# A change to a kernel

A Trainium2 kernel in raw Bass. Each change is traced through the code before it is run; then its result is given, and at the end why.

## The inputs

From the reference program:

~~~python
D_MODEL = 1024
BATCH = 1
SEQ = 128
DEPTH = 2
DEC_BATCH = 1
DEC_SEQ = 256
PAST_LEN = 128
GRID_W = 64
MOD_CHUNKS = 6
EPS = 1e-6
POOL_WIDTH = D_MODEL // 2
POOL_GROUPS = 4
POOL_GROUP_W = POOL_WIDTH // POOL_GROUPS
POOL_WINDOWS = (2, 4, 8, 16)
N_Q_HEADS = 8
N_KV_HEADS = 2
GQA_GROUP = N_Q_HEADS // N_KV_HEADS
HEAD_DIM = 64
ATTN_WIDTH = N_Q_HEADS * HEAD_DIM
KV_WIDTH = N_KV_HEADS * HEAD_DIM
WINDOW = 128
BLOCK = 128
ROPE_BASE = 10000.0
ATTN_SCALE = HEAD_DIM ** -0.5
SSD_HEADS = 16
SSD_HEADDIM = 64
SSD_INNER = SSD_HEADS * SSD_HEADDIM
SSD_GROUPS = 2
HEADS_PER_GROUP = SSD_HEADS // SSD_GROUPS
D_STATE = 128
CONV_W = 5
CHUNK = 128
CONV_CH = SSD_INNER + 2 * SSD_GROUPS * D_STATE
N_BRANCH = 3
D_FF = 4 * D_MODEL
IN_SIZES = (POOL_WIDTH, ATTN_WIDTH, KV_WIDTH, KV_WIDTH, SSD_INNER, CONV_CH, 2 * SSD_HEADS, N_BRANCH * D_MODEL)
IN_COLS = sum(IN_SIZES)
kernel_name = "hybrid_pool_swa_ssd_prefix_dit_step"
~~~

The reference program's inputs, by name, type and shape:

~~~text
x_prompt: float32 [1, 128, 1024]
x_sample: float32 [1, 256, 1024]
cache_k: float32 [1, 2, 128, 2, 64]
cache_v: float32 [1, 2, 128, 2, 64]
state_ssd: float32 [1, 2, 2, 16, 64, 128]
c: float32 [1, 1024]
c_ctx: float32 [1024]
w_mod: float32 [2, 1024, 6144]
b_mod: float32 [2, 6144]
norm1_g: float32 [2, 1024]
norm2_g: float32 [2, 1024]
w_in: float32 [2, 1024, 6944]
pool_w: float32 [2, 4, 128, 128]
pool_scale: float32 [2, 512]
w_pool_o: float32 [2, 512, 1024]
q_norm_g: float32 [2, 64]
k_norm_g: float32 [2, 64]
attn_sink: float32 [2, 8]
w_attn_o: float32 [2, 512, 1024]
conv_w: float32 [2, 5, 1536]
conv_b: float32 [2, 1536]
dt_bias: float32 [2, 2, 16]
a_log: float32 [2, 2, 16]
d_skip: float32 [2, 16]
ssd_norm_g: float32 [2, 1024]
w_ssd_o: float32 [2, 1024, 1024]
w_out: float32 [2, 1024, 1024]
w_mlp1: float32 [2, 1024, 4096]
w_mlp2: float32 [2, 4096, 1024]
~~~

## The kernel

This version passes the check below. Parts that the changes do not touch are left out, as marked.

~~~python
from contextlib import ExitStack
import numpy as np
import concourse.bass as bass
from concourse import mybir
F32 = mybir.dt.float32
F32R = mybir.dt.float32r
ALU = mybir.AluOpType
ACT = mybir.ActivationFunctionType
AX_X = mybir.AxisListType.X
P = 128
D = 1024
KT = D // P
DEPTH = 2
CTX = 128
LAT = 256
T = CTX + LAT
# ... lines 17 to 31 left out
C_DT = C_XBC + 1536
C_GATE = C_DT + 2 * SH
KVD_COLS = 256 + 2 * SH
WINDOWS = (2, 4, 8, 16)
CONV_W = 5
CPW = 2 + CTX + 2 + LAT + 2
CVW = CTX + 2 + LAT
PPW = 8 + CTX + 8 + LAT + 8
SEG = ((0, CTX), (CTX, T))
# ... lines 41 to 47 stand in the diff
NEXT_MOD = {6 * n + 5: range(MOD_GAP + 4 * n, MOD_GAP + 4 * n + 4) for n in range(10)}
def unit_order():
    def run(l, name, n, first=0):
        return [(l, name, i) for i in range(first, first + n)]
    out = []
    for l in range(DEPTH):
        out += run(0, "mod1", 16) if l == 0 else run(l, "mod2", MOD_GAP, 32 - MOD_GAP)
        out += run(l, "kvd", 4) + run(l, "q", 4)
        for u in run(l, "xbc", 12) + run(l, "pool", 4):
            out += [u] + [(0, "mod2", n) for n in FIRST_MOD2.get(u[1:], ()) if l == 0]
        fill = [u for name, n in POOL_FILL for u in run(l, name, n)]
        for i in range(12):
            out.append(fill[i])
            out += [(0, "mod2", n) for n in FIRST_MOD2.get(("round", i), ()) if l == 0]
        for name, n in SSD_FILL:
            out += run(l, name, n)
        out += run(l, "z", 8) + run(l, "gsb", 4) + run(l, "so", 8) + run(l, "wo", 8)
        mods = run(l + 1, "mod1", 16) + run(l + 1, "mod2", 32 - MOD_GAP) if l + 1 < DEPTH else []
        out += mods[0:MOD_GAP]
        for i in range(64):
            out += run(l, "mlp", 1, i) + [mods[n] for n in NEXT_MOD.get(i, ()) if mods]
# ... lines 69 to 74 stand in the diff
_loads = [0] * RAW
for _n, (_l, _name, _i) in enumerate(ORDER):
    STEP_ENDS.append((STEP_ENDS[-1] if _n else 0) + STEPS_OF.get(_name, 2))
    _loads[_n % RAW] += 32 if _name == "kvd" else 16
    LOADS.append(_loads[_n % RAW])
    if _name[0:3] != "mod":
        SPLIT.append(_n)
SPLIT_AT = {u: n for n, u in enumerate(SPLIT)}
def tile_banks():
# ... lines 84 to 92 left out
    for l, name, i in ORDER:
# ... lines 94 to 101 left out
        elif name == "z":
# ... lines 103 to 105 left out
        elif name[0:3] == "mod":
            if l == 0 and i == 0:
                claim((l, name, 0), (3,))
        elif name in ("poa", "pob", "aoa", "aob"):
            for m in range(2):
                claim((l, name, 2 * i + m), free)
        elif i % 2 == 0:
# ... lines 113 to 123 left out
for _name, _n in (("ident", P), ("upper", P), ("lower", P), ("ones", P), ("mask1", P), ("mask2", P),
# ... lines 125 to 128 left out
def constants():
# ... lines 130 to 137 left out
    put("ones", np.ones((P, P), np.float32))
# ... lines 139 to 165 left out
def backbone_step(nc, consts, x_prompt, x_sample, cache_k, cache_v, state_ssd, c, c_ctx, w_mod, b_mod, norm1_g,
# ... lines 167 to 189 left out
    with ExitStack() as ctx:
# ... lines 191 to 195 left out
        def sem(name):
            return ctx.enter_context(nc.semaphore(name))
# ... lines 198 to 210 left out
        arena_g = sb("arena_g", [P, 4 * T + KT * T])
# ... lines 212 to 220 left out
        tb = sb("tb", [P, 4, 392])
        rows_a = sb("rows_a", [100, P])
        rows_b = sb("rows_b", [48, P])
        pcols = sb("pcol", [P, DEPTH, 148])
# ... lines 225 to 227 left out
        modcs = sb("modc", [P, DEPTH, 48, 2])
        coefs = sb("coef", [P, DEPTH, 2, KT, 2])
# ... lines 230 to 235 left out
        y_ps = ctx.enter_context(nc.psum_tensor("y_ps", [P, 2, 512], F32))
        aux = y_ps[:, 1, :]
        ybank = y_ps[:, 0, :]
# ... lines 239 to 241 left out
        ident, upper, lower, ones = const("ident"), const("upper"), const("lower"), const("ones")
# ... lines 243 to 249 left out
        qkT_at = (seg_ps[:, 0, :], seg_ps[:, 1, :], ybank, aux, seg_ps[:, 0, :])
        crow = arena_s[0:16, 0:P]
        modrow = arena_s[:, 4096 + 4 * PPW:4096 + 4 * PPW + 512]
        gate = [arena_g[:, k * T:(k + 1) * T] for k in range(4)]
        merged = arena_g[:, 4 * T:].rearrange("p (k t) -> p k t", k=KT)
        val = arena_g[:, 0:TT * P].rearrange("p (t n) -> p t n", t=TT)
        qk = arena_g[:, TT * P:TT * P + 1920].rearrange("p (t n) -> p t n", t=TT)
        rtmp = arena_g[:, 2304:4224].rearrange("p (t n) -> p t n", t=TT)
# ... lines 258 to 260 left out
        st = arena_s[:, 4096:6144].rearrange("p (d n) -> p d n", d=4)
        stage = arena_s[:, 6144:7680].rearrange("p (d n) -> p d n", d=3)
        qT = arena_s[:, 0:1536].rearrange("p (h t) -> p h t", h=4)
        kT = arena_s[:, 1536:2560].rearrange("p (h t) -> p h t", h=2)
        prob = arena_s[:, 2560:3328].rearrange("p (h t) -> p h t", h=2)
        kdup = arena_s[:, 2560:3584].rearrange("p (n c) -> p n c", n=4)
        probT = arena_s[:, 3328:4096].rearrange("p (h t) -> p h t", h=2)
        pu = arena_s[:, 4096:4096 + 4 * PPW].rearrange("p (g t) -> p g t", g=4)
        pwin = arena_s[:, 4096 + 4 * PPW:4096 + 6 * PPW].rearrange("p (g t) -> p g t", g=2)
# ... lines 270 to 275 stand in the diff
        adt_slots = tb[:].rearrange("p a b -> p (a b)")[:, 0:6 * P]
        acs_part = tb[:].rearrange("p a b -> p (a b)")[:, 0:6 * P]
        log_slots = tb[:].rearrange("p a b -> p (a b)")[:, 6 * P:12 * P]
        spread = blo_low[:].rearrange("p k t -> p (k t)")[:, 0:8 * P].rearrange("p (b h i) -> p b h i", b=2, h=4)
        ytmp = tb[:].rearrange("p a b -> p (a b)")[:, 0:512]
        def columns(l):
            pcol = pcols[:, l, :]
            return (pcol[:, 0:60].rearrange("p (w j) -> p w j", w=CONV_W), pcol[:, 60:72], pcol[:, 72:80], pcol[:, 80:88],
                    pcol[:, 88:92], pcol[:, 92:100], pcol[:, 100:148])
# ... lines 285 to 289 left out
        den, rden, ysum, yrs = small[:, 16:18], small[:, 18:20], small[:, 20:23], small[:, 24:27]
        ssq = small[:, 32:62]
        rsq = small[:, 64:94]
        hbias = small[:, 96:100].rearrange("p (n v) -> p n v", v=2)
        raw_loaded = [sem(f"raw_loaded{i}") for i in range(RAW)]
        hi_ready, lo_ready, gemm_step = sem("hi_ready"), sem("lo_ready"), sem("gemm_step")
        const_loaded, x_loaded, param_loaded, column_loaded = (sem("const_loaded"), sem("x_loaded"), sem("param_loaded"),
                                                               sem("column_loaded"))
        tri_ready, ctrans, csil_ready, c4_ready = (sem("tri_ready"), sem("ctrans"), sem("csil_ready"),
# ... lines 299 to 305 stand in the diff
        qkv_ready, qksq_ready, qkn_ready, qkrot_half, qkrot_ready = (sem("qkv_ready"), sem("qksq_ready"),
                                                         sem("qkn_ready"), sem("qkrot_half"), sem("qkrot_ready"))
        qkT_done, qkT_ready = sem("qkT_done"), sem("qkT_ready")
        scores_ready, nbias_ready, probs_exp, sexp_ready, probs_ready = (sem("scores_ready"), sem("nbias_ready"),
                                                            sem("probs_exp"), sem("sexp_ready"), sem("probs_ready"))
        sadd_ready = sem("sadd_ready")
        pT_done, pT_ready, pv_done, attn_hi, attn_ready = (sem("pT_done"), sem("pT_ready"), sem("pv_done"),
                                                           sem("attn_hi"), sem("attn_ready"))
        cpad_ready, conv_ready, silu_ready, xtm_done, xtm_ready = (sem("cpad_ready"), sem("conv_ready"),
# ... lines 315 to 324 left out
        st_ready, stT_ready = sem("st_ready"), sem("stT_ready")
# ... lines 326 to 328 left out
        state_loaded, state_staged, state_out = sem("state_loaded"), sem("state_staged"), sem("state_out")
# ... lines 330 to 375 left out
        def _(sp):
# ... lines 377 to 422 left out
            for l in range(DEPTH):
# ... lines 424 to 450 left out
                def load_states(g):
                    for e in range(2):
                        a = (l * 2 + e) * 1024 + g * 512
                        sp.dma_start(stage[:, 1 + e, :].rearrange("p (k n) -> p k n", k=4),
                                     state_r[a:a + 512, :].rearrange("(k p) n -> p k n", p=P)).then_inc(state_loaded, 16)
                def store_states(g):
                    for e in range(2):
                        sp.wait_ge(state_staged, (l * 2 + g) * 2 + e + 1)
                        a = (l * 2 + e) * 1024 + g * 512
                        sp.dma_start(new_state_r[a:a + 512, :].rearrange("(k p) n -> p k n", p=P),
                                     stage[:, 1 + e, :].rearrange("p (k n) -> p k n", k=4)).then_inc(state_out, 16)
# ... lines 462 to 491 left out
                if l + 1 < DEPTH:
# ... lines 493 to 505 left out
            sp.wait_ge(state_out, DEPTH * 64)
            sp.wait_ge(kv_out, DEPTH * 32)
# ... lines 508 to 512 left out
        def _(pe):
# ... lines 514 to 526 left out
            for l in range(DEPTH):
# ... lines 528 to 558 left out
                def gemm_mod(of, name, i):
                    n, kq = i // 4, i % 4
                    u = UNIT[of, name, i]
                    pe.wait_ge(raw_loaded[u % RAW], LOADS[u])
                    if of:
                        dst = seg_ps[:, name == "mod2", :]
                    else:
                        dst = (claim((of, name, 0)) if i == 0 else bank[BANKS[of, name, 0][0]])[:]
# ... lines 567 to 573 left out
                def mod_columns(of, part):
                    n, at = ((4, 384), (8, 416))[part]
                    pe.wait_ge(modrow_ready, of * 2 + part + 1)
                    for j in range(4):
                        ins = nc.tensor.matmul(aux[:, at + 2 * n * j:at + 2 * n * (j + 1)], modrow[:, tm_cols(j)],
                                               comb[:, 0:2 * n], start=True, stop=True, skip_group_check=True)
                    ins.then_inc(modcol_done, 1)
                def row_transposes(of):
                    pe.wait_ge(column_loaded, (of + 1) * 7 * 16)
# ... lines 583 to 592 stand in the diff
                        gemm_mod(0, "mod1", i)
                    for k in range(KT):
                        stats(0, 0, (k,))
                        gemm_mod(0, "mod1", 4 + k)
                    for i in range(12, 16):
                        gemm_mod(0, "mod1", i)
                    mod_columns(0, 0)
                else:
                    for i in range(32 - MOD_GAP, 32):
# ... lines 602 to 612 left out
                def x_transposes(j):
# ... lines 614 to 616 left out
                    src = tb[:, 2 + j % 2, 0:CVW] if j < 8 else bc_cm[:, j - 8, :]
# ... lines 618 to 670 left out
                def pv(i):
# ... lines 672 to 675 left out
                    for n, v in enumerate(vals):
                        for h in range(2):
                            ins = nc.tensor.matmul(ybank[64 * h:64 * h + 64, 384:512], v, probT[:, h, tm_cols(n)],
# ... lines 679 to 689 left out
                def fill(n=1):
                    for _ in range(n):
                        name, i = fillers[filled[0]]
                        filled[0] += 1
                        if name in GATES:
                            gemm_cm(name, i, ahi, alo, 4 * (i % 2), i % 2 == 0, i % 2 == 1)
                            continue
                        if name == "poa" and i == 0:
                            pe.wait_ge(pmix_ready, l * 4 + 4)
                        if name == "aoa" and i == 0:
                            pe.wait_ge(attn_ready, l * 12 + 12)
                        gemm_cm(name, i, bhi, blo, 4 if name[0] == "a" else 0, True, True)
# ... lines 702 to 728 left out
                ins = nc.tensor.matmul(aux[:, 96:192], ones, adt, start=True, stop=True, skip_group_check=True)
# ... lines 730 to 742 left out
                def ydiag(g, t):
                    pe.wait_ge(w_ready, (l * 2 + g) * 3 + t + 1)
                    if t or g:
                        pe.wait_ge(y_free, (l * 2 + g) * 3 + t)
                    for h in range(HG):
                        ins = nc.tensor.matmul(ybank[:, h * 64:h * 64 + 64], ew[:, (g + t) % 2, h, :],
                                               xbuf[:, t, (g * HG + h) * 64:(g * HG + h) * 64 + 64], start=h == 0, stop=h == 7,
                                               skip_group_check=True)
                    ins.then_inc(ydiag_done, 1)
                for g in range(2):
# ... lines 753 to 762 left out
                    def yoff(n, t, e, s):
                        single(g, n)
                        a, b = CV[t]
                        nc.tensor.matmul(aux, bc_cm[:, 2 + g, a:b], st[:, s, :], start=True, stop=True).then_inc(aux_done, 1)
                    slot = SSD_SLOTS[g]
# ... lines 768 to 776 left out
                    pe.wait_ge(state_loaded, (l * 2 + g + 1) * 32)
                    transposes4(1, stage[:, 1])
                    seg(g, 1)
                    fill(slot[1])
                    transposes4(2, stage[:, 2])
                    seg(g, 2)
                    fill(slot[2])
                    ydiag(g, 0)
                    state_sum(3, 2)
# ... lines 786 to 814 stand in the diff
                for i in range(4):
                    gemm_cm("gsb", i, ahi, alo, 4 * (i % 2), i % 2 == 0, i % 2 == 1)
                pe.wait_ge(yn_ready, l * TT + TT)
                pe.wait_ge(seg_taken, (l + 1) * 12)
                pe.wait_ge(aux_free, (l + 1) * 26)
                spare = (seg_ps[:, 0, :], seg_ps[:, 1, :], ybank, aux)
                for k in range(KT):
                    if k >= 4:
                        pe.wait_ge(ssd_ready, l * KT + k - 3)
                    for t in range(TT):
                        ins = nc.tensor.transpose(spare[k % 4][:, tm_cols(t)], xbuf[:, t, tm_cols(k)], ident)
                    ins.then_inc(ytrans, 1)
                for b in range(4):
                    for kh in range(2):
                        if b == 0:
                            pe.wait_ge(ssd_ready, l * KT + 4 * kh + 4)
                        gemm_cm("so", 2 * b + kh, ahi, alo, 4 * kh, kh == 0, kh == 1)
                for b in range(4):
                    for kh in range(2):
# ... lines 834 to 841 stand in the diff
                    for name, i in later[0:MOD_GAP]:
                        gemm_mod(l + 1, name, i)
                hx, lx = ([t[:, k, :] for k in range(KT)] for t in (ahi_all, alo_all))
                for q in range(4):
                    for j in range(16):
                        kh = j % 2
                        if j < 8:
                            if j < 2 and q == 0:
                                pe.wait_ge(h_ready, l * 2 * KT + KT + 4 * kh + 4)
                            gemm_cm("mlp", 16 * q + j, hx, lx, 4 * kh, kh == 0, kh == 1, T + 2)
                            if j == 0 and q == 0:
                                stats(l, 1, (6, 7))
                        else:
                            if j < 10:
                                pe.wait_ge(hid_ready, (l * 4 + q) * KT + 4 * kh + 4)
                            gemm_cm("mlp", 16 * q + j, bhi, blo, 4 * kh, kh == 0, kh == 1)
                        for n in NEXT_MOD.get(16 * q + j, ()) if later else ():
                            gemm_mod(l + 1, *later[n])
                        if l + 1 < DEPTH and (q, j) == (0, 3):
# ... lines 861 to 868 stand in the diff
            for k in range(KT):
                if k >= 4:
                    pe.wait_ge(out_staged, k - 3)
                for t in range(TT):
                    ins = nc.tensor.transpose(bank[k % 4][:, tm_cols(t)], xT[:, k, tm_cols(t)], ident)
                ins.then_inc(ytm_done, 1)
        @block.scalar
        def _(act):
# ... lines 877 to 898 left out
            for l in range(DEPTH):
                convw, convb, n1col, n2col, pscol, ssdcol, bmcol = columns(l)
                def ahead(name, i):
                    weights_to(split_end(l, name, i))
                def done(name, i, m=None, of=l):
                    act.wait_ge(gemm_step, step_end(of, name, i, m))
                def squares(of, norm, k):
                    if norm == 0:
# ... lines 907 to 914 stand in the diff
                        act.wait_ge(t_ready, l * KT + k + 1)
                        for v, (a, b) in enumerate(SEG):
                            ins = nc.scalar.activation(ahi[k][:, a:b], tb[:, 2 + k % 2, a:b], ACT.Identity,
                                                       bias=modcs[:, l, k, v:v + 1], scale=coefs[:, l, 0, k, v:v + 1])
                        ins.then_inc(h_hi, 1)
                def scaled_hi(k):
                    for v, (a, b) in enumerate(SEG):
                        ins = nc.scalar.activation(ahi[k][:, a:b], xT[:, k, a:b], ACT.Copy, scale=coefs[:, l, 1, k, v:v + 1])
                    ins.then_inc(h_hi, 1)
                def mod_rows(of, part):
                    name = ("mod1", "mod2")[part]
                    done(name, (15, 31)[part], of=of)
                    if of == 0 and part == 1:
                        act.wait_ge(pooled_ready, 4)
                    if of * 2 + part:
                        act.wait_ge(modcol_done, of * 2 + part)
                    src = seg_ps[:, part, :] if of else bank[BANKS[of, name, 0][0]][:]
                    nc.scalar.copy(modrow, src).then_inc(modrow_ready, 1)
                def column_copy(of):
# ... lines 934 to 940 stand in the diff
                    squares(0, 0, 1)
                    column_copy(0)
                    for k in range(2, KT):
                        squares(0, 0, k)
                root(0, tb[:, 0, 0:T])
                if l == 0:
                    mod_rows(0, 0)
                for kq in range(4):
# ... lines 949 to 973 left out
                def conv_out(b):
                    for j in (2 * b, 2 * b + 1):
                        act.wait_ge(conv_ready, l * 12 + j + 1)
                        dst = tb[:, 2 + j % 2, 0:CVW] if j < 8 else bc_cm[:, j - 8, :]
                        nc.scalar.activation(dst, tb[:, 2 + j % 2, 0:CVW], ACT.Silu).then_inc(silu_ready, 1)
# ... lines 979 to 1031 left out
                def attn_round(i):
                    t, hp = i // 4, i % 4
                    act.wait_ge(pv_done, l * 12 + i + 1)
                    nc.scalar.copy(bhi[4 + hp][:, tm_cols(t)], ybank[:, 384:512]).then_inc(attn_hi, 1)
# ... lines 1036 to 1041 left out
                def gate_rows(name, i):
                    for m in range(2):
# ... lines 1044 to 1048 left out
                        elif name == "gsb":
# ... lines 1050 to 1059 left out
                def fill(n=1):
                    for _ in range(n):
                        name, i = filler[filled[0]]
                        filled[0] += 1
                        ahead(name, i)
                        if name in GATES and i % 2 == 1:
                            gate_rows(name, i)
# ... lines 1067 to 1097 left out
                def seg_exp(g, t):
                    act.wait_ge(seg_taken, (l * 2 + g) * 6 + 2 * t + 2)
                    rows = ew[:, (g + t) % 2].rearrange("p h i -> p (h i)")
                    nc.scalar.activation(rows, rows, ACT.Exp).then_inc(exp_ready, 1)
# ... lines 1102 to 1105 left out
                for g in range(2):
                    def keep(n, dst, signal, value):
                        evac(g, n, dst, signal)
                        act.wait_ge(signal, value)
                        act.sem_inc(aux_free, 1)
                    slot = SSD_SLOTS[g]
                    fill(slot[0])
                    seg_copy(g, 0)
                    keep(1, st[:, 0, :], st_ready, (l * 2 + g) * 2 + 1)
                    seg_exp(g, 0)
                    fill(slot[1])
                    keep(2, st[:, 1, :], st_ready, (l * 2 + g) * 2 + 2)
                    seg_copy(g, 1)
# ... lines 1119 to 1135 stand in the diff
                        i = 3 * n + t
                        done("z", 4 * n + 3, t)
                        if i >= 2:
                            act.wait_ge(yz_ready, l * 6 + i - 1)
                        else:
                            act.wait_ge(y_free, (l + 1) * 6)
                        nc.scalar.activation(dtx[:, i % 2, :], bank[BANKS[l, "z", i][0]][:], ACT.Silu).then_inc(zs_ready, 1)
                for t in range(TT):
                    if t == 2:
# ... lines 1145 to 1154 left out
                for k in range(KT):
                    act.wait_ge(ytrans, l * KT + k + 1)
                    spare = (seg_ps[:, 0, :], seg_ps[:, 1, :], ybank, aux)[k % 4]
# ... lines 1158 to 1172 left out
                for q in range(4):
                    for b in range(4):
                        if l + 1 < DEPTH and (q, b) == (1, 3):
                            mod_rows(l + 1, 0)
                        ahead("mlp", 16 * q + 2 * b + 1)
                        for m in range(2):
# ... lines 1179 to 1183 left out
                            row = tb[:, 2 + k % 2, 0:T]
                            for v, (c, d) in enumerate(SEG):
                                ins = nc.scalar.activation(row[:, c:d], tb[:, k % 2, c:d], ACT.Relu, bias=hbias[:, k % 2, v:v + 1])
# ... lines 1187 to 1189 left out
                        if l + 1 < DEPTH and q == 0 and b == 2:
                            column_copy(l + 1)
                    for b in range(4):
                        ahead("mlp", 16 * q + 8 + 2 * b + 1)
                        if l + 1 < DEPTH and q == 3:
# ... lines 1195 to 1201 left out
        def _(dve):
# ... lines 1203 to 1221 left out
            for l in range(DEPTH):
# ... lines 1223 to 1228 left out
                def norm_rows():
                    rstd = tb[:, 0, 0:T]
                    dve.wait_ge(root_ready, l * 2 + 1)
                    link(nc.vector.reciprocal(rstd, rstd))
                    def scaled(k):
                        nc.vector.tensor_tensor(tb[:, 2 + k % 2, 0:T], xT[:, k, :], rstd, ALU.mult).then_inc(t_ready, 1)
                    scaled(0)
                    scaled(1)
                    for k in range(KT):
                        dve.wait_ge(h_hi, l * 2 * KT + k + 1)
                        row = tb[:, 2 + k % 2, :]
                        for v, (a, b) in enumerate(SEG):
                            ins = nc.vector.tensor_scalar(row[:, a:b], row[:, a:b], coef[:, 0, k, v:v + 1], modc[:, k, v:v + 1],
                                                          ALU.mult, ALU.add)
# ... lines 1243 to 1256 left out
                def modulation(of, part):
                    n1, n2, bm = columns(of)[2], columns(of)[3], columns(of)[6]
                    a, b = ((0, 16), (16, 48))[part]
                    n, at = ((4, 384), (8, 416))[part]
                    dve.wait_ge(modcol_done, of * 2 + part + 1)
                    if part == 0:
                        dve.wait_ge(pcol_ready, of + 1)
                    nc.vector.tensor_tensor(modcs[:, of, a:b, :].rearrange("p (n j) v -> p n j v", j=4),
                                            aux[:, at:at + 8 * n].rearrange("p (j n v) -> p n j v", j=4, v=2),
                                            bm[:, a:b].rearrange("p (n j) -> p n j", j=4).unsqueeze(3)
                                            .to_broadcast([P, n, 4, 2]), ALU.add)\
                        .then_inc(modc_ready, 1)
                    dve.wait_ge(modc_ready, of * 2 + part + 1)
                    gain = (n1, n2)[part]
                    s = (8, 32)[part]
                    link(nc.vector.scalar_tensor_tensor(coefs[:, of, part], modcs[:, of, s:s + 8, :], 1.0,
                                                        gain.unsqueeze(2).to_broadcast([P, KT, 2]), ALU.add, ALU.mult))
# ... lines 1274 to 1289 left out
                def conv(b):
                    ahead("xbc", 2 * b + 1)
                    for j in (2 * b, 2 * b + 1):
# ... lines 1293 to 1295 left out
                        elif j >= 10:
                            dve.wait_ge(silu_ready, l * 12 + j - 1)
                        row, src = tb[:, 2 + j % 2, 0:CVW], cpad[:, j % 2, :]
                        link(nc.vector.tensor_scalar(row, src[:, 0:CVW], convw[:, 0, j:j + 1], convb[:, j:j + 1], ALU.mult, ALU.add))
                        for w in range(1, CONV_W):
                            ins = nc.vector.scalar_tensor_tensor(row, src[:, w:w + CVW], convw[:, w, j:j + 1], row, ALU.mult, ALU.add)
# ... lines 1302 to 1304 left out
                def qk_norm():
                    dve.wait_ge(qksq_ready, l + 1)
                    heads = [P, TT, NQK, HD]
                    nc.vector.tensor_reduce(ssq, rtmp.rearrange("p t (h d) -> p t h d", d=HD), AX_X, ALU.add).then_inc(qkss_ready, 1)
# ... lines 1309 to 1320 left out
                def qk_rope():
                    qkh = qk.rearrange("p t (h d) -> p t h d", d=HD)
                    rt = rtmp.rearrange("p t (h d) -> p t h d", d=HD)
                    for t in (1, 2):
                        link(nc.vector.tensor_tensor(rt[:, 0], qkh[:, t], rope[:, t - 1, 0:1, :].to_broadcast([P, NQK, HD]), ALU.mult))
                        dve.wait_ge(qkrot_half, l * 4 + 2 * t)
                        ins = nc.vector.tensor_tensor(qkh[:, t], rt[:, 0], rt[:, t], ALU.add)
# ... lines 1328 to 1330 left out
                def softplus():
                    by_t = lambda v: v.rearrange("p (t h) -> p t h", t=TT)
                    wide = lambda v: v.unsqueeze(1).to_broadcast([P, TT, 2 * SH])
                    nc.vector.tensor_tensor(by_t(dtv), by_t(dtr), wide(dtb), ALU.add).then_inc(dt_step, 1)
# ... lines 1335 to 1337 left out
                    nc.vector.tensor_scalar(dtw, dte, 1.0, None, ALU.add).then_inc(dt_step, 1)
                    dve.wait_ge(dt_step, l * 4 + 3)
                    link(nc.vector.tensor_scalar(dtm, dtw, 1.0, None, ALU.is_equal))
                    link(nc.vector.scalar_tensor_tensor(dtd, dtw, -1.0, dtm, ALU.add, ALU.add))
# ... lines 1342 to 1344 left out
                    link(nc.vector.tensor_tensor(dtl, dtl, dtm, ALU.add))
                    link(nc.vector.tensor_tensor(dtl, dtl, dte, ALU.mult))
                    link(nc.vector.scalar_tensor_tensor(dta, dtv, 0.0, dtl, ALU.max, ALU.add))
# ... lines 1348 to 1364 left out
                def head_max(i):
# ... lines 1366 to 1372 left out
                    nc.vector.tensor_tensor(sadd, nbias, sink[:, 2 * hp:2 * hp + 2], ALU.add).then_inc(sadd_ready, 1)
                def head_norm(i):
                    n = P if i < 4 else 3 * P
                    dve.wait_ge(sexp_ready, l * 12 + i + 1)
                    link(nc.vector.tensor_tensor(den, den, sexp, ALU.add))
# ... lines 1378 to 1381 left out
                def attn_rest(i):
                    t, hp = i // 4, i % 4
                    dve.wait_ge(attn_hi, l * 12 + i + 1)
                    nc.vector.tensor_tensor(blo[4 + hp][:, tm_cols(t)], ybank[:, 384:512], bhi[4 + hp][:, tm_cols(t)].bitcast(F32),
# ... lines 1386 to 1397 left out
                def gated(k, at, tile, dst, gates):
                    dve.wait_ge(gate_ready, l * 24 + at + 1)
                    nc.vector.scalar_tensor_tensor(dst, gates, 1.0, bank[BANKS[tile][0]][:, 0:T], ALU.add, ALU.mult)\
                        .then_inc(gated_ready, 1)
                def fill(n=1):
                    for _ in range(n):
                        name, i = filler[filled[0]]
                        filled[0] += 1
                        ahead(name, i)
                        if name not in GATED:
                            continue
                        half, attn = name[2] == "b", name[0] == "a"
                        for m in range(2):
                            k = 4 * half + 2 * i + m
                            at = 8 * attn + k
                            done(name, i, m)
                            gated(k, at, (l, name, 2 * i + m), mtmp if attn else merged[:, k, :], gate[k % 4] if attn else merged[:, k, :])
                            if attn:
                                dve.wait_ge(gated_ready, l * 24 + at + 1)
                                link(nc.vector.tensor_tensor(merged[:, k, :], merged[:, k, :], mtmp, ALU.add))
# ... lines 1418 to 1434 left out
                link(nc.vector.scalar_tensor_tensor(acs_row, acs_hi.bitcast(F32), hi_part, acs_part, ALU.mult, ALU.add))
                nc.vector.tensor_scalar(acs_hi, acs_row.bitcast(F32), keep_col, unit_col, ALU.mult, ALU.add).then_inc(rows_ready, 1)
                dve.wait_ge(rows_ready, l * 2 + 1)
                nc.vector.tensor_scalar(acs_row, acs_row.bitcast(F32), keep_row, unit_row, ALU.mult, ALU.add).then_inc(rows_ready, 1)
# ... lines 1439 to 1442 left out
                def pick(g, t):
                    dve.wait_ge(seg_taken, (l * 2 + g) * 6 + 2 * t + 1)
                    dve.wait_ge(seg_done, (l * 2 + g) * 6 + 2 * t + 2)
                    nc.vector.copy_predicated(ew[:, (g + t) % 2], backward.unsqueeze(1).to_broadcast([P, HG, P]),
                                              seg_ps[:].rearrange("p b (h i) -> p (b h) i", i=P)).then_inc(seg_taken, 1)
                def weigh(g, t):
                    dve.wait_ge(exp_ready, (l * 2 + g) * 3 + t + 1)
                    rows = ew[:, (g + t) % 2]
                    nc.vector.tensor_tensor(rows, rows, cbs[:, t, :].unsqueeze(1).to_broadcast([P, HG, P]), ALU.mult)\
                        .then_inc(w_ready, 1)
                def skip_columns(g):
                    diag = tb[:, 3, 0:T].rearrange("p (t n) -> p t n", t=TT)
                    link(nc.vector.tensor_tensor(diag, cbs[:], ident.unsqueeze(1).to_broadcast([P, TT, P]), ALU.mult))
                    link(nc.vector.tensor_reduce(cb_diag[:], diag, AX_X, ALU.add))
                    back = dta.rearrange("p (t e h) -> p t e h", t=TT, e=2)[:, :, 1, g * 8:g * 8 + 8]
                    link(nc.vector.tensor_tensor(skips[:, g], back, cb_diag[:].unsqueeze(2).to_broadcast([P, TT, HG]), ALU.mult))
                    nc.vector.tensor_tensor(skips[:, g], skips[:, g], dskip[:, g * 8:g * 8 + 8].unsqueeze(1)
                                            .to_broadcast([P, TT, HG]), ALU.add).then_inc(skip_ready, 1)
# ... lines 1461 to 1465 left out
                def next_state(g, n, t, e, src, dst):
                    dve.wait_ge(st_ready, (l * 2 + g) * 2 + src + 1)
                    link(nc.vector.tensor_tensor(heads(st[:, dst, :]), heads(st[:, src, :]), per_head(etot, t, e, g), ALU.mult))
                    dve.wait_ge(aux_done, (l * 2 + g) * 13 + n + 1)
                    nc.vector.tensor_tensor(st[:, dst, :], st[:, dst, :], aux, ALU.add).then_inc(aux_free, 1)
                def y_diag(g, t):
                    cols = slice(g * 512, g * 512 + 512)
                    dve.wait_ge(xd_ready, (l * 2 + g) * 3 + t + 1)
                    dve.wait_ge(ydiag_done, (l * 2 + g) * 3 + t + 1)
                    dve.wait_ge(dtxd_ready, (l * 2 + g) * 4 + (4, 2, 1)[t])
                    nc.vector.tensor_tensor(xbuf[:, t, cols], dtx[:, (g + t) % 2, :], ybank, ALU.add).then_inc(y_free, 1)
                    dve.wait_ge(y_free, (l * 2 + g) * 3 + t + 1)
                def y_off(g, n, t, e):
                    cols = slice(g * 512, g * 512 + 512)
                    dve.wait_ge(aux_done, (l * 2 + g) * 13 + n + 1)
                    nc.vector.tensor_tensor(heads(ytmp), heads(aux), per_head(eac, t, e, g), ALU.mult).then_inc(aux_free, 1)
                    dve.wait_ge(aux_free, (l * 2 + g) * 13 + n + 1)
                    link(nc.vector.tensor_tensor(xbuf[:, t, cols], xbuf[:, t, cols], ytmp, ALU.add))
                for g in range(2):
                    slot = SSD_SLOTS[g]
                    fill(slot[0])
                    dve.wait_ge(aux_done, (l * 2 + g) * 13 + 1)
                    if g:
                        dve.wait_ge(w_ready, (l * 2 + g) * 3)
                    nc.vector.tensor_copy(cbs[:], aux[:, 0:T].rearrange("p (t n) -> p t n", t=TT)).then_inc(aux_free, 1)
                    dve.wait_ge(aux_free, (l * 2 + g) * 13 + 1)
                    pick(g, 0)
# ... lines 1493 to 1522 stand in the diff
                        cols = slice(n * 512, n * 512 + 512)
                        dve.wait_ge(zs_ready, l * 6 + 3 * n + t + 1)
                        nc.vector.tensor_tensor(xbuf[:, t, cols], xbuf[:, t, cols], dtx[:, (3 * n + t) % 2, :], ALU.mult)\
                            .then_inc(yz_ready, 1)
                ahead("gsb", 1)
                dve.wait_ge(yroot_ready, l + 1)
                link(nc.vector.reciprocal(yrs, yrs))
                for t in range(TT):
                    nc.vector.tensor_scalar(xbuf[:, t, :], xbuf[:, t, :], yrs[:, t:t + 1], None, ALU.mult).then_inc(yn_ready, 1)
                ahead("gsb", 3)
                for k in range(KT):
                    dve.wait_ge(ssd_hi, l * KT + k + 1)
                    spare = (seg_ps[:, 0, :], seg_ps[:, 1, :], ybank, aux)[k % 4]
                    nc.vector.scalar_tensor_tensor(alo[k][:, :], spare[:, 0:T], ssdcol[:, k:k + 1], ahi[k][:, :].bitcast(F32),
                                                   ALU.mult, ALU.subtract).then_inc(ssd_ready, 1)
                for b in range(4):
                    ahead("so", 2 * b + 1)
                    for m in range(2):
# ... lines 1541 to 1544 left out
                        nc.vector.tensor_tensor(merged[:, k, :], merged[:, k, :], mtmp, ALU.add).then_inc(merged_full, 1)
# ... lines 1546 to 1548 left out
                def add_to_x(k, gain, psum, signal):
                    for v, (a, b) in enumerate(SEG):
                        ins = nc.vector.scalar_tensor_tensor(xT[:, k, a:b], psum[:, a:b], modc[:, gain + k, v:v + 1], xT[:, k, a:b],
                                                             ALU.mult, ALU.add)
# ... lines 1553 to 1569 left out
                for q in range(4):
                    for b in range(4):
                        ahead("mlp", 16 * q + 2 * b + 1)
                        n = (l * 4 + q) * KT + 2 * b
                        for m in range(2):
# ... lines 1575 to 1579 left out
                            nc.vector.tensor_tensor(tb[:, m, 0:T], psum[:, 0:T], rstd2, ALU.mult).then_inc(scaled_ready, 1)
                        for m in range(2):
                            k = 2 * b + m
                            row = tb[:, 2 + m, 0:T]
                            dve.wait_ge(relu_ready, n + m + 1)
                            nc.vector.tensor_tensor(tb[:, m, 0:T], row, row, ALU.mult).then_inc(hid_sq, 1)
                            dve.wait_ge(hid_sq, n + m + 1)
                            dve.wait_ge(hid_hi, n + m + 1)
                            nc.vector.tensor_tensor(blo[k][:, :], tb[:, m, 0:T], bhi[k][:, :].bitcast(F32), ALU.subtract)\
                                .then_inc(hid_ready, 1)
                    for b in range(4):
                        if l + 1 < DEPTH and (q, b) == (1, 2):
                            modulation(l + 1, 0)
                        ahead("mlp", 16 * q + 8 + 2 * b + 1)
                        for m in range(2):
                            k = 2 * b + m
                            done("mlp", 16 * q + 8 + 2 * b + 1, m)
                            add_to_x(k, 40, bank[BANKS[l, "mlp", 16 * q + 8 + k][0]], x_mlp)
        @block.gpsimd
        def _(pool):
            pool_links = [0]
            def link(ins):
# ... lines 1602 to 1607 stand in the diff
                pool.wait_ge(qkn_ready, l + 1)
                for t in (1, 2):
                    x = qk[:, t, :].rearrange("p (a j i) -> p a j i", j=2, i=16)
                    dst = rtmp[:, t, :].rearrange("p (a j i) -> p a j i", j=2, i=16)
                    s = rope[:, t - 1, 1, :].rearrange("p (a j i) -> p a j i", a=2, j=2)
                    for j in range(2):
                        half = s[:, :, j, :].unsqueeze(1).to_broadcast([P, NQK, 2, 16])
                        nc.gpsimd.tensor_tensor(dst[:, :, j, :].rearrange("p (h a) i -> p h a i", a=2),
                                                x[:, :, 1 - j, :].rearrange("p (h a) i -> p h a i", a=2), half, ALU.mult)\
                            .then_inc(qkrot_half, 1)
                for g in range(4):
# ... lines 1619 to 1622 left out
                    link(nc.gpsimd.tensor_tensor(pwin[:, 0, 1:PPW], u[:, 0:PPW - 1], u[:, 1:PPW], ALU.add))
                    lo, hi, shift = 1, PPW, 1
                    for level in range(1, g + 1):
                        lo, hi = lo + shift, hi - shift
                        a, b = pwin[:, (level - 1) % 2, :], pwin[:, level % 2, :]
                        link(nc.gpsimd.tensor_tensor(b[:, lo:hi], a[:, lo - shift:hi - shift], a[:, lo + shift:hi + shift], ALU.add))
# ... lines 1629 to 1634 left out
                def spread_rows(g, i):
                    if i >= 2 or g:
                        pool.wait_ge(seg_done, (l * 2 + g) * 6 + i - 1)
                    nc.gpsimd.tensor_tensor(spread[:, i % 2], acs_col[:, i, :].bitcast(F32).unsqueeze(1).to_broadcast([P, 4, P]),
                                            own_head.unsqueeze(2).to_broadcast([P, 4, P]), ALU.mult).then_inc(spread_ready, 1)
                pool.wait_ge(rows_ready, l * 2 + 2)
                spread_rows(0, 0)
                spread_rows(0, 1)
# ... lines 1643 to 1647 left out
                def skip_rows(g, t):
                    n = g * 3 + t
                    if t == 0:
                        pool.wait_ge(skip_ready, l * 2 + g + 1)
                    if n >= 2:
                        pool.wait_ge(y_free, l * 6 + n - 1)
                    weighted(dtx[:, n % 2, :], skips[:, g, t, :], g, t).then_inc(xd_ready, 1)
                for g in range(2):
                    def to_end(buf, t, e, n):
                        if n is not None:
                            pool.wait_ge(aux_done, (l * 2 + g) * 13 + n)
                        a = t * 32 + e * 16 + g * 8
                        weighted(dtxd[:, buf, :], wdec[:, a:a + 8], g, t).then_inc(dtxd_ready, 1)
                    if g:
                        spread_rows(g, 0)
                        spread_rows(g, 1)
                    spread_rows(g, 2)
                    to_end(0, 2, 1, None if g == 0 else -13 + 6)
# ... lines 1666 to 1676 stand in the diff
        "dt_bias", "a_log", "d_skip", "ssd_norm_g", "w_ssd_o", "w_out", "w_mlp1", "w_mlp2"]
_OUTS = [(1, CTX, D), (1, LAT, D), (1, DEPTH, CTX, NKV, HD), (1, DEPTH, CTX, NKV, HD), (1, DEPTH, 2, SH, 64, 128)]
def kernel(**inputs):
    import concourse.bacc as _bacc
    from concourse.bass_utils import run_bass_kernel_spmd as _run
    nc = _bacc.Bacc("TRN2", target_bir_lowering=False, num_devices=1)
    arrays, args = {"consts_dram": constants()}, []
    args.append(nc.dram_tensor("consts_dram", (P, CONST_COLS), F32, kind="ExternalInput").ap())
    for name in _INS:
        a = np.ascontiguousarray(inputs[name])
# ... lines 1687 to 1693 left out
~~~

## The check

Each version is built for the chip and then run in the instruction-level simulator with its race detector on. The run must end, and the outputs must be finite and agree with the reference within bounds. A version can fail by a data race, a semaphore race, a deadlock, NaN or inf, wrong values, a read of memory that it has not written, or a refusal by the build. The simulator fills memory that was never written with NaN and refuses most reads of bytes that still belong to an earlier tile.

## Change 1, to the kernel above

~~~diff
--- before.py
+++ after.py
@@ -41,7 +41,7 @@
 STEPS_OF = {"mod1": 1, "mod2": 1, "kvd": 3, "q": 3, "z": 3}
 POOL_FILL = (("gpa", 4), ("gpb", 4), ("poa", 2), ("pob", 2))
 SSD_FILL = (("gaa", 4), ("aoa", 2), ("gab", 4), ("aob", 2), ("gsa", 4))
-SSD_SLOTS = ((2, 1, 1, 1, 0, 1, 0, 0, 0, 1, 0, 1, 0), (1, 1, 1, 1, 1, 1, 0, 0, 0, 1, 0, 1, 0))
+SSD_SLOTS = ((2, 1, 1, 1, 1, 0, 1, 1), (1, 1, 1, 1, 1, 1, 1, 1))
 MOD_GAP = 4
 FIRST_MOD2 = {("xbc", 3): range(0, 4), ("xbc", 7): range(4, 8), ("xbc", 11): range(8, 12), ("pool", 3): range(12, 16),
               **{("round", i): range(16 + 2 * i, 18 + 2 * i) for i in range(8)}}
@@ -69,6 +69,7 @@
     return out
 ORDER = unit_order()
 UNIT = {u: n for n, u in enumerate(ORDER)}
+SUMMED = 6
 RAW = 8
 WS = 4
 STEP_ENDS, LOADS, SPLIT = [], [], []
@@ -270,6 +271,7 @@
         cpad = arena_s[:, 6544:6544 + 2 * CPW].rearrange("p (j t) -> p j t", j=2)
         mtmp = tb[:, 2, 0:T]
         rstd2 = arena_s[:, 0:T]
+        sq_sum = arena_g[:, 0:T]
         acs_hi = bhi_all[:, 2:4, :].rearrange("p k t -> p (k t)")
         acs_col = bhi_all[:, 2:4, :].rearrange("p k t -> p (k t)").rearrange("p (i n) -> p i n", n=P)
         acs_row = bhi_all[:, 0:2, :].rearrange("p k t -> p (k t)")
@@ -299,7 +301,7 @@
                                                               sem("c4_ready"))
         xtrans, pads_zeroed = sem("xtrans"), sem("pads_zeroed")
         ptrans, pcol_ready = sem("ptrans"), sem("pcol_ready")
-        sq_ready, sq_used, stats_ready, rstd_ready = sem("sq_ready"), sem("sq_used"), sem("stats_ready"), sem("rstd_ready")
+        sq_ready, sq_used, sq_summed = sem("sq_ready"), sem("sq_used"), sem("sq_summed")
         modrow_ready, modcol_done, modc_ready = sem("modrow_ready"), sem("modcol_done"), sem("modc_ready")
         t_ready, h_hi, h_ready = sem("t_ready"), sem("h_hi"), sem("h_ready")
         x_wo, x_mlp = sem("x_wo"), sem("x_mlp")
@@ -583,10 +585,14 @@
                     nc.tensor.transpose(aux[:, 0:100], rows_a[:], ident[0:100, 0:100])
                     nc.tensor.transpose(aux[:, 100:148], rows_b[:], ident[0:48, 0:48]).then_inc(ptrans, 1)
                 def stats(of, norm, k_range):
+                    summed = of or norm
                     for k in k_range:
-                        pe.wait_ge(sq_ready, (of * 2 + norm) * KT + k + 1)
-                        nc.tensor.matmul(ybank[:, 0:T], ones, tb[:, k % 2, 0:T], start=k == 0, stop=k == KT - 1)\
-                            .then_inc(sq_used, 1)
+                        if summed and k == SUMMED - 1:
+                            pe.wait_ge(sq_summed, (of * 2 + norm) * (SUMMED - 1))
+                        else:
+                            pe.wait_ge(sq_ready, (of * 2 + norm) * KT + k + 1)
+                        nc.tensor.matmul(ybank[:, 0:T], ones, sq_sum if summed and k < SUMMED else tb[:, k % 2, 0:T],
+                                         start=k == (SUMMED - 1 if summed else 0), stop=k == KT - 1).then_inc(sq_used, 1)
                 if l == 0:
                     row_transposes(0)
                     for i in range(4):
@@ -786,29 +792,24 @@
                     seg(g, 3)
                     fill(slot[3])
                     state_sum(4, 1)
+                    fill(slot[4])
                     seg(g, 4)
-                    fill(slot[4])
                     state_sum(5, 0)
-                    fill(slot[5])
+                    ydiag(g, 1)
                     pe.wait_ge(stT_ready, (l * 2 + g) * 2 + 1)
                     transposes4(6, stage[:, 0])
-                    ydiag(g, 1)
                     seg(g, 5)
-                    fill(slot[6])
                     state_sum(7, 0)
-                    fill(slot[7])
+                    fill(slot[5])
                     pe.wait_ge(stT_ready, (l * 2 + g) * 2 + 2)
                     transposes4(8, stage[:, 0])
-                    fill(slot[8])
                     yoff(9, 1, 0, 0)
-                    fill(slot[9])
+                    fill(slot[6])
+                    yoff(10, 1, 1, 3)
                     ydiag(g, 2)
-                    yoff(10, 1, 1, 3)
-                    fill(slot[10])
                     yoff(11, 2, 0, 2)
-                    fill(slot[11])
+                    fill(slot[7])
                     yoff(12, 2, 1, 1)
-                    fill(slot[12])
                 assert filled[0] == len(fillers)
                 for i in range(8):
                     gemm_tm("z", i, 512)
@@ -834,8 +835,7 @@
                         if b == 0:
                             pe.wait_ge(m_ready, l * KT + 4 * kh + 4)
                         gemm_cm("wo", 2 * b + kh, bhi, blo, 4 * kh, kh == 0, kh == 1)
-                    if b >= 1:
-                        stats(l, 1, (2 * b - 2, 2 * b - 1))
+                stats(l, 1, (SUMMED - 1,))
                 later = []
                 if l + 1 < DEPTH:
                     later = [("mod1", i) for i in range(16)] + [("mod2", i) for i in range(32 - MOD_GAP)]
@@ -861,8 +861,8 @@
                             row_transposes(l + 1)
                         if l + 1 < DEPTH and (q, j) == (1, 9):
                             mod_columns(l + 1, 0)
-                        if l + 1 < DEPTH and q == 3 and j in (11, 13, 15):
-                            stats(l + 1, 0, (j - 11, j - 10))
+                        if l + 1 < DEPTH and (q, j) == (3, 15):
+                            stats(l + 1, 0, (SUMMED - 1,))
                 if l + 1 < DEPTH:
                     stats(l + 1, 0, (6, 7))
             pe.wait_ge(x_mlp, (DEPTH * 4 + 1) * KT)
@@ -907,8 +907,10 @@
                         act.wait_ge(x_mlp, of * 4 * KT + k + 1)
                     else:
                         act.wait_ge(x_wo, of * KT + k + 1)
-                    if k >= 2:
-                        act.wait_ge(sq_used, (of * 2 + norm) * KT + k - 1)
+                    if k >= 2 and of == norm == 0:
+                        act.wait_ge(sq_used, k - 1)
+                    elif k >= 2:
+                        act.wait_ge(sq_summed, (of * 2 + norm - 1) * (SUMMED - 1) + max(k - 2, 1))
                     nc.scalar.activation(tb[:, k % 2, 0:T], xT[:, k, :], ACT.Square).then_inc(sq_ready, 1)
                 def h_rows(k_range):
                     for k in k_range:
@@ -934,7 +936,7 @@
                     act.wait_ge(ptrans, of + 1)
                     nc.scalar.copy(pcols[:, of, :], aux[:, 0:148]).then_inc(pcol_ready, 1)
                 def root(norm, dst):
-                    act.wait_ge(sq_used, (l * 2 + norm + 1) * KT)
+                    act.wait_ge(sq_used, KT + (l * 2 + norm) * (KT + 1 - SUMMED))
                     nc.scalar.activation(dst, ybank[:, 0:T], ACT.Sqrt, bias=eps, scale=1.0 / D).then_inc(root_ready, 1)
                 if l == 0:
                     squares(0, 0, 0)
@@ -1119,17 +1121,15 @@
                     fill(slot[2])
                     seg_exp(g, 1)
                     fill(slot[3])
+                    fill(slot[4])
                     seg_copy(g, 2)
-                    fill(slot[4])
                     keep(5, stage[:, 0, :], stT_ready, (l * 2 + g) * 2 + 1)
+                    keep(6, stage[:, 1, :], state_staged, (l * 2 + g) * 2 + 1)
+                    keep(7, stage[:, 0, :], stT_ready, (l * 2 + g) * 2 + 2)
+                    seg_exp(g, 2)
                     fill(slot[5])
-                    keep(6, stage[:, 1, :], state_staged, (l * 2 + g) * 2 + 1)
-                    seg_exp(g, 2)
-                    fill(slot[6])
-                    keep(7, stage[:, 0, :], stT_ready, (l * 2 + g) * 2 + 2)
-                    fill(slot[7])
                     keep(8, stage[:, 2, :], state_staged, (l * 2 + g) * 2 + 2)
-                    fill(sum(slot[8:]))
+                    fill(slot[6] + slot[7])
                 for n in range(2):
                     ahead("z", 4 * n + 3)
                     for t in range(TT):
@@ -1493,30 +1493,25 @@
                     skip_columns(g)
                     fill(slot[1])
                     weigh(g, 0)
+                    fill(slot[2])
                     pick(g, 1)
-                    fill(slot[2])
                     next_state(g, 3, 2, 1, 1, 3)
+                    weigh(g, 1)
                     fill(slot[3])
-                    weigh(g, 1)
+                    next_state(g, 4, 1, 0, 0, 2)
                     y_diag(g, 0)
-                    next_state(g, 4, 1, 0, 0, 2)
                     fill(slot[4])
+                    y_diag(g, 1)
+                    pick(g, 2)
                     fill(slot[5])
-                    pick(g, 2)
+                    weigh(g, 2)
+                    y_off(g, 9, 1, 0)
                     fill(slot[6])
-                    y_diag(g, 1)
-                    weigh(g, 2)
+                    y_off(g, 10, 1, 1)
+                    y_diag(g, 2)
+                    y_off(g, 11, 2, 0)
                     fill(slot[7])
-                    fill(slot[8])
-                    y_off(g, 9, 1, 0)
-                    fill(slot[9])
-                    y_diag(g, 2)
-                    y_off(g, 10, 1, 1)
-                    fill(slot[10])
-                    y_off(g, 11, 2, 0)
-                    fill(slot[11])
                     y_off(g, 12, 2, 1)
-                    fill(slot[12])
                 for n in range(2):
                     ahead("z", 4 * n + 3)
                     for t in range(TT):
@@ -1602,6 +1597,13 @@
                 pool_links[0] += 1
                 ins.then_inc(pool_link, 1)
                 pool.wait_ge(pool_link, pool_links[0])
+            def square_sum(of, norm):
+                for n in range(1, SUMMED):
+                    pool.wait_ge(sq_ready, (of * 2 + norm) * KT + n + 1)
+                    if n > 1:
+                        pool.wait_ge(sq_summed, (of * 2 + norm - 1) * (SUMMED - 1) + n - 1)
+                    nc.gpsimd.tensor_tensor(sq_sum, tb[:, 0, 0:T] if n == 1 else sq_sum, tb[:, n % 2, 0:T], ALU.add)\
+                        .then_inc(sq_summed, 1)
             for l in range(DEPTH):
                 pool.wait_ge(qkv_ready, (l + 1) * 6)
                 nc.gpsimd.tensor_tensor(rtmp, qk, qk, ALU.mult).then_inc(qksq_ready, 1)
@@ -1666,11 +1668,11 @@
                     to_end(1, 1, 0, None if g == 0 else -13 + 8)
                     spread_rows(g, 3)
                     skip_rows(g, 0)
+                    skip_rows(g, 1)
+                    spread_rows(g, 4)
                     to_end(0, 0, 0, 4)
-                    spread_rows(g, 4)
+                    spread_rows(g, 5)
                     to_end(1, 0, 1, 5)
-                    spread_rows(g, 5)
-                    skip_rows(g, 1)
                     skip_rows(g, 2)
 _INS = ["x_prompt", "x_sample", "cache_k", "cache_v", "state_ssd", "c", "c_ctx", "w_mod", "b_mod", "norm1_g", "norm2_g",
         "w_in", "pool_w", "pool_scale", "w_pool_o", "q_norm_g", "k_norm_g", "attn_sink", "w_attn_o", "conv_w", "conv_b",
~~~

### Trace

1. The hunks, in the diff's order.
- `SSD_SLOTS`: 13 slots per group become 8.
- New constant `SUMMED = 6`.
- New view `sq_sum = arena_g[:, 0:T]` in SBUF, the same bytes as `gate[0]`.
- Semaphores: `stats_ready` and `rstd_ready` go, `sq_summed` is new.
- PE `stats`: outside (of, norm) = (0, 0), k = 5 waits on `sq_summed`, reads `sq_sum` and opens the group in `ybank`.
- PE SSD loop: `fill`, `seg`, `ydiag` and `yoff` reordered.
- PE after "wo": one call, `stats(l, 1, (5,))`.
- PE in the MLP: one call, `stats(l + 1, 0, (5,))` at (q, j) = (3, 15).
- ACT `squares`: the reuse of `tb[:, k % 2]` waits on `sq_summed` outside (0, 0).
- ACT `root`: new `sq_used` target.
- ACT SSD loop reordered.
- DVE SSD loop reordered.
- GpSimd: new function `square_sum`.
- GpSimd SSD loop reordered.

2. Slot counts. `SSD_FILL` holds 4 + 2 + 4 + 2 + 4 = 16 units. The new tuples sum to 2+1+1+1+1+0+1+1 = 8 and 8, so 16. The printed lines of PE, ACT and DVE reach `slot[7]` and no higher index. PE's `fill(slot[0])` is in lines left out. With it, `assert filled[0] == len(fillers)` is met.

3. The removed semaphores. No printed line uses `stats_ready` or `rstd_ready`. The lines left out cannot be checked for them.

4. SSD reorder: can the waits form a cycle? Take l = 0, g = 0.
- PE now issues `ydiag(0, 1)` before `transposes4(6, ...)`. It needs `w_ready` 2 and `y_free` 1.
- `w_ready` 2 comes from `weigh(0, 1)`, after `pick(0, 1)` (`seg_done` 4, from `seg(g, 3)`) and `seg_exp(0, 1)`. PE has issued `seg(g, 3)` earlier.
- `y_free` 1 comes from `y_diag(0, 0)`, which needs `xd_ready` 1, `ydiag_done` 1 and `dtxd_ready` 4.
- `dtxd_ready` 4 is `to_end(1, 0, 1, 5)`. Ahead of it on GpSimd stand `skip_rows(0, 1)` (n = 1, no wait), `spread_rows(0, 4)` (`seg_done` 3), `to_end(0, 0, 0, 4)` (`aux_done` 4) and `spread_rows(0, 5)` (`seg_done` 4). It waits itself for `aux_done` 5, the step numbered 4.
- All of these come from PE work placed before `ydiag(0, 1)`, so the chain resolves.
- For g = 1, `skip_rows(1, 1)` has n = 4 and waits for `y_free` 3, given by `y_diag(0, 2)` in the previous group.

5. The rest of the SSD loop. ACT runs `keep(5)`, `keep(6)` and `keep(7)` before `seg_exp(g, 2)`. That call needs `seg_taken` 6 from `pick(g, 2)`, which follows `y_diag(g, 1)` (`ydiag_done` 2) and waits for `seg_done` 6 from `seg(g, 5)`. PE issues both before its `fill(slot[5])`, and ACT and DVE reach their own `fill(slot[5])` without any later PE step. `fill(slot[6])` follows step 9 on PE and on DVE, and `keep(8)` on ACT. `ydiag(g, 2)` needs `w_ready` 3 and `y_free` 2 for g = 0, both earlier on DVE than `y_off(g, 10, 1, 1)`. The bodies of `seg`, `single`, `state_sum`, `evac` and `seg_copy` are left out. Every printed wait in this part has a producer ahead of it.

6. Does the early `skip_rows(g, 1)` overwrite a live `dtx` slot? It writes `dtx[:, n % 2]`. For g = 0 that is slot 1, while `y_diag(0, 0)` reads slot (0 + 0) % 2 = 0. For g = 1, n = 4 gives slot 0, last read by `y_diag(0, 2)`, whose own increment is the `y_free` 3 waited for. `y_diag(g, 1)` overwrites `xbuf[:, 1, cols]` only after `xd_ready` and `dtxd_ready` show that GpSimd has read it. On DVE `y_diag(g, 1)` precedes `y_off(g, 9, 1, 0)` and `y_diag(g, 2)` precedes `y_off(g, 11, 2, 0)`, and `y_diag` ends in `dve.wait_ge(y_free, ...)`. The accesses are ordered.

7. `ybank` with the earlier `ydiag(g, 1)`. The write waits for `y_free`, incremented by the DVE instruction that reads `ybank`. `aux` is `y_ps[:, 1, :]`, the other 2 KiB bank, so its traffic does not share the bank.

8. The `sq_used` count. `stats(0, 0)` issues 8 matmuls; every later norm issues k = 5, 6, 7, so 3. `root` waits for `KT + (l * 2 + norm) * (KT + 1 - SUMMED)`: 8, 11, 14, 17. These match 8, 8 + 3, 8 + 6, 8 + 9. `start` is set at k = 5 for a summed norm, the first matmul of its group. The first norm has `summed` = 0 and behaves as before, with ACT's wait `sq_used >= k - 1` equal to the old value.

9. `square_sum` as written. For (0, 1), n = 1 waits for `sq_ready` 10 and adds `tb[:, 0]` and `tb[:, 1]`. n = 5 waits for `sq_ready` 14 and `sq_summed` 4 and brings the count to 5. All operands are in SBUF, which is legal for GpSimd. The count would meet PE's `(of * 2 + norm) * (SUMMED - 1)` = 5.

10. Who calls it? `square_sum` is a new name, so any call must be an added line of the diff. The only added line holding the name is `def square_sum(of, norm):`. The last hunk shows the end of the GpSimd layer loop: `skip_rows(g, 2)` is followed directly by `_INS = [`. The function is never called, so its instructions are never emitted. Its `.then_inc(sq_summed, 1)` is the only increment of that semaphore, which is also a new name. `sq_summed` stays 0 and `sq_sum` is never written under that name.

11. The waits on `sq_summed`, l = 0, second norm.
- PE finishes the "wo" units and calls `stats(0, 1, (5,))`. `summed` is 1 and k equals `SUMMED - 1`, so `pe.wait_ge(sq_summed, 5)` executes with the value 0. PE never passes it.
- ACT in `squares(0, 1, k)`: k = 0 and 1 have no reuse wait. At k = 2 the `elif` branch waits for (1 − 1)·5 + max(0, 1) = 1, which is not met either. The call site is in lines left out; the PE wait is printed in full and suffices.
- With PE stopped, no "mlp" step increments `gemm_step`, so DVE's `done("mlp", ...)` cannot pass. GpSimd blocks at `qkv_ready` 12 for l = 1, and the final `sp.wait_ge(state_out, DEPTH * 64)` lacks the stores of layer 1.

12. Could the read of `sq_sum` fail first? The matmul that reads it stands behind the wait that never passes, so it does not execute. No stale value reaches `ybank` and no output is formed from it.

13. Weighing. The SSD reorder runs earlier in time than the second norm, but steps 4 to 7 found each printed access ordered and each printed wait satisfiable; some helper bodies are left out there. The unmet wait on `sq_summed` is certain on every schedule and rests on printed lines only. The forecast is a hang in layer 0 at `stats(l, 1, (SUMMED - 1,))`, with PE waiting for 5 on a semaphore that nothing increments.

Verdict before the run: it deadlocks (chance of passing: 2 in 100).

### Result

The version deadlocked.

~~~text
DeadlockException: Deadlock detected!
simulate(): machine quiescent with 60 timeline(s) still parked — deadlock:
  core 0 I-10537: parked on SemWait { wait: SyncWait { sync_type: semaphore, id: 125, ant_name: Some("sq_summed"), wait_mode: sem_ge_imm, wait_value: Some(1), wait_reg: None }, receive_overhead_ns: 8 }
  core 0 I-13138: parked on SemWait { wait: SyncWait { sync_type: semaphore, id: 130, ant_name: Some("h_hi"), wait_mode: sem_ge_imm, wait_value: Some(11), wait_reg: None }, receive_overhead_ns: 7 }
[cut]
~~~

## Trying a fix

Steps 10 and 11 found it: the parked `sq_summed` wait for 1 matches ACT's k = 2; the `h_hi` wait for 11 is likely downstream, and the message is cut. Calls of `square_sum` are needed after each GpSimd layer's SSD work, for (l, 1), then (l + 1, 0).

~~~diff
--- before.py
+++ after.py
@@ -1675,4 +1675,7 @@
                     to_end(1, 0, 1, 5)
                     skip_rows(g, 2)
+                square_sum(l, 1)
+                if l + 1 < DEPTH:
+                    square_sum(l + 1, 0)
 _INS = ["x_prompt", "x_sample", "cache_k", "cache_v", "state_ssd", "c", "c_ctx", "w_mod", "b_mod", "norm1_g", "norm2_g",
         "w_in", "pool_w", "pool_scale", "w_pool_o", "q_norm_g", "k_norm_g", "attn_sink", "w_attn_o", "conv_w", "conv_b",
~~~

The three calls raise `sq_summed` to 5, 10 and 15, which are PE's targets, and every reuse wait of ACT falls within those counts. GpSimd reaches each call before its next `qkv_ready` wait. The new risk is `sq_sum` on the bytes of `gate[0]`: a left-out user of that arena, such as an early load, could race with it. The printed readers are ordered ahead through `x_wo` and `sq_ready`, so a pass is likely. Chance of passing: 85 in 100.

The patched version passed the check.

The run confirms that the added calls let every wait end and that the check finds no race on `sq_sum`, which shares its bytes with `gate[0]`; the patched version was not run on a chip. The patch cures the fault: the sums are really formed and signalled before PE reads them. It gives up no part of the change and adds no wait outside `square_sum`. The left-out users of the arena passed with it but stay unread.

## Why change 1 failed

The rule comes from the code: a `wait_ge` whose target no emitted instruction can reach never passes, and a function that is defined but not called emits nothing. Before the change, this reuse of `tb` waited on `sq_used`, which PE incremented with each matmul of `stats`. A chip would hang too (not run): the Trainium skill, "Debugging Trainium Hangs", names unsatisfiable semaphore waits as a cause.

The trace in hindsight. Step 10 decided it, and step 11 computed ACT's target of 1. Step 11's "PE finishes the "wo" units" rested on left-out lines, and step 13's "PE waiting for 5" stands in no printed line of the message; PE may be parked earlier, behind the stopped ACT and the `h_hi` waiter. Steps 2 to 5 and the call site of `squares(0, 1, k)` also rested on left-out lines. The patched version differs from the failing one only by the added calls, so the SSD reorder, the slot counts and the removed semaphores pass the check.

To carry over. When a change adds a semaphore together with a helper that increments it, find the call of that helper among the added lines and count the increments actually emitted against every wait target on each engine.
